# A change to a kernel

A Trainium2 kernel in Tile for eight cores. Each change is traced through the code before it is run; then its result is given, and at the end why.

## The reference

~~~python
import math
import jax, jax.numpy as jnp
from jax import lax
import numpy as np
D_MODEL = 1024
BATCH = 1
SEQ = 256
DEPTH = 2
MIX_WIDTH = D_MODEL
GMLP_WIDTH = MIX_WIDTH // 2
N_GMLP_HEADS = 8
GMLP_HEAD_DIM = GMLP_WIDTH // N_GMLP_HEADS
CHUNK = 128
DIFF_WIDTH = MIX_WIDTH - GMLP_WIDTH
N_DIFF_HEADS = 4
DIFF_V_DIM = DIFF_WIDTH // N_DIFF_HEADS
DIFF_HEAD_DIM = DIFF_V_DIM // 2
BLOCK_Q = 128
IN_WIDTH = 2 * GMLP_WIDTH + 3 * DIFF_WIDTH
D_FF = ((8 * D_MODEL // 3 + 127) // 128) * 128
N_EXPERTS = 8
TOP_K = 2
D_FF_EXPERT = D_FF
N_DENSE = (DEPTH + 1) // 2
N_MOE = DEPTH // 2
N_MOD = 6
EPS = 1e-6
kernel_name = "hybrid_gmlp_diffattn_moe_adaln"
def _rms(x):
    xf = x.astype(jnp.float32)
    return (xf * lax.rsqrt(jnp.mean(xf * xf, axis=-1, keepdims=True) + EPS)).astype(x.dtype)
def rmsnorm(x, g):
    return _rms(x) * g
def swiglu(h, w_gate, w_up, w_down):
    return (jax.nn.silu(h @ w_gate) * (h @ w_up)) @ w_down
def gmlp_mixer(u, v, vnorm_g, w_s, b_s):
    B, S, _ = u.shape
    u = jax.nn.gelu(u)
    v = jax.nn.gelu(v).reshape(B, S // CHUNK, CHUNK, N_GMLP_HEADS, GMLP_HEAD_DIM)
    v = _rms(v) * vnorm_g.reshape(N_GMLP_HEADS, GMLP_HEAD_DIM)
    causal = jnp.tril(jnp.ones((CHUNK, CHUNK), dtype=bool))
    ws = jnp.where(causal[None], w_s, jnp.zeros_like(w_s))
    vm = jnp.einsum('gts,bcsgd->bctgd', ws, v) + b_s.T[:, :, None]
    return u * vm.reshape(B, S, GMLP_WIDTH)
def diff_attention(q, k, v, lam, lam_init, subln_g):
    B, S, H, _, dh = q.shape
    scale = dh ** -0.5
    nb = S // BLOCK_Q
    qb = q.reshape(B, nb, BLOCK_Q, H, 2, dh).transpose(1, 0, 2, 3, 4, 5)
    kpos = jnp.arange(S)
    def block(args):
        qi, i = args
        s = jnp.einsum('bqhmd,bkhmd->bhmqk', qi, k).astype(jnp.float32) * scale
        qpos = i * BLOCK_Q + jnp.arange(BLOCK_Q)
        allowed = kpos[None, :] <= qpos[:, None]
        s = jnp.where(allowed, s, -jnp.inf)
        p = jax.nn.softmax(s, axis=-1)
        a = p[:, :, 0] - lam * p[:, :, 1]
        return jnp.einsum('bhqk,bkhd->bqhd', a.astype(v.dtype), v)
    o = lax.map(block, (qb, jnp.arange(nb)))
    o = o.transpose(1, 0, 2, 3, 4).reshape(B, S, H, v.shape[-1])
    o = _rms(o) * subln_g * (1.0 - lam_init)
    return o.reshape(B, S, H * v.shape[-1])
def moe_swiglu(h, w_router, w_gate, w_up, w_down):
    B, S, D = h.shape
    hf = h.reshape(B * S, D)
    logits = (hf @ w_router).astype(jnp.float32)
    top_v, top_i = lax.top_k(logits, TOP_K)
    top_w = jax.nn.softmax(top_v, axis=-1)
    gates = jnp.sum(jax.nn.one_hot(top_i, N_EXPERTS, dtype=jnp.float32) * top_w[..., None], axis=1)
    gates = gates.astype(h.dtype)
    out = jnp.zeros_like(hf)
    for e in range(N_EXPERTS):
        out = out + gates[:, e:e + 1] * swiglu(hf, w_gate[e], w_up[e], w_down[e])
    return out.reshape(B, S, D)
def setup_float32(seed: int = 0) -> dict:
    key = jax.random.key(0)
    ks = jax.random.split(key, 32)
    f32 = jnp.float32
    nrm = lambda k, shape, s: jax.random.normal(k, shape, f32) * s
    D = D_MODEL
    return {
        "x": nrm(ks[0], (BATCH, SEQ, D), 1.0),
        "c": nrm(ks[1], (BATCH, D), 1.0),
        "w_ada": nrm(ks[2], (DEPTH, D, N_MOD * D), 0.5 * D ** -0.5),
        "b_ada": nrm(ks[3], (DEPTH, N_MOD * D), 0.02),
        "norm1_g": 1.0 + nrm(ks[4], (DEPTH, D), 0.02),
        "norm2_g": 1.0 + nrm(ks[5], (DEPTH, D), 0.02),
        "w_in": nrm(ks[6], (DEPTH, D, IN_WIDTH), D ** -0.5),
        "w_out": nrm(ks[7], (DEPTH, MIX_WIDTH, D), MIX_WIDTH ** -0.5),
        "gmlp_vnorm_g": 1.0 + nrm(ks[8], (DEPTH, GMLP_WIDTH), 0.02),
        "gmlp_ws": nrm(ks[9], (DEPTH, N_GMLP_HEADS, CHUNK, CHUNK), CHUNK ** -0.5),
        "gmlp_bs": 1.0 + nrm(ks[10], (DEPTH, N_GMLP_HEADS, CHUNK), 0.1),
        "lam_q1": nrm(ks[11], (DEPTH, DIFF_HEAD_DIM), 0.1),
        "lam_k1": nrm(ks[12], (DEPTH, DIFF_HEAD_DIM), 0.1),
        "lam_q2": nrm(ks[13], (DEPTH, DIFF_HEAD_DIM), 0.1),
        "lam_k2": nrm(ks[14], (DEPTH, DIFF_HEAD_DIM), 0.1),
        "diff_subln_g": 1.0 + nrm(ks[15], (DEPTH, DIFF_V_DIM), 0.02),
        "ffn_w_gate": nrm(ks[16], (N_DENSE, D, D_FF), D ** -0.5),
        "ffn_w_up": nrm(ks[17], (N_DENSE, D, D_FF), D ** -0.5),
        "ffn_w_down": nrm(ks[18], (N_DENSE, D_FF, D), D_FF ** -0.5),
        "w_router": nrm(ks[19], (N_MOE, D, N_EXPERTS), D ** -0.5),
        "moe_w_gate": nrm(ks[20], (N_MOE, N_EXPERTS, D, D_FF_EXPERT), D ** -0.5),
        "moe_w_up": nrm(ks[21], (N_MOE, N_EXPERTS, D, D_FF_EXPERT), D ** -0.5),
        "moe_w_down": nrm(ks[22], (N_MOE, N_EXPERTS, D_FF_EXPERT, D), D_FF_EXPERT ** -0.5),
        "final_g": 1.0 + nrm(ks[23], (D,), 0.02),
    }
def reference_float32(x, c, w_ada, b_ada, norm1_g, norm2_g, w_in, w_out, gmlp_vnorm_g, gmlp_ws, gmlp_bs,
              lam_q1, lam_k1, lam_q2, lam_k2, diff_subln_g, ffn_w_gate, ffn_w_up, ffn_w_down,
              w_router, moe_w_gate, moe_w_up, moe_w_down, final_g):
    B, S, D = x.shape
    sc = jax.nn.silu(c)
    splits = [GMLP_WIDTH, 2 * GMLP_WIDTH, 2 * GMLP_WIDTH + DIFF_WIDTH, 2 * GMLP_WIDTH + 2 * DIFF_WIDTH]
    for l in range(DEPTH):
        mod = sc @ w_ada[l] + b_ada[l]
        sh1, sc1, g1, sh2, sc2, g2 = [m[:, None, :] for m in jnp.split(mod, N_MOD, axis=-1)]
        h = rmsnorm(x, norm1_g[l]) * (1.0 + sc1) + sh1
        z = h @ w_in[l]
        u_a, v_a, q_b, k_b, v_b = jnp.split(z, splits, axis=-1)
        out_a = gmlp_mixer(u_a, v_a, gmlp_vnorm_g[l], gmlp_ws[l], gmlp_bs[l])
        lam_init = 0.8 - 0.6 * math.exp(-0.3 * l)
        lam = (jnp.exp(jnp.sum((lam_q1[l] * lam_k1[l]).astype(jnp.float32)))
               - jnp.exp(jnp.sum((lam_q2[l] * lam_k2[l]).astype(jnp.float32))) + lam_init)
        q = q_b.reshape(B, S, N_DIFF_HEADS, 2, DIFF_HEAD_DIM)
        k = k_b.reshape(B, S, N_DIFF_HEADS, 2, DIFF_HEAD_DIM)
        v = v_b.reshape(B, S, N_DIFF_HEADS, DIFF_V_DIM)
        out_b = diff_attention(q, k, v, lam, lam_init, diff_subln_g[l])
        y = jnp.concatenate([out_a, out_b], axis=-1) @ w_out[l]
        x = x + g1 * y
        h = rmsnorm(x, norm2_g[l]) * (1.0 + sc2) + sh2
        if l % 2 == 0:
            i = l // 2
            f = swiglu(h, ffn_w_gate[i], ffn_w_up[i], ffn_w_down[i])
        else:
            i = l // 2
            f = moe_swiglu(h, w_router[i], moe_w_gate[i], moe_w_up[i], moe_w_down[i])
        x = x + g2 * f
    return rmsnorm(x, final_g)
_drawn_inputs = setup_float32
def setup_float32(seed=0):
    import zlib
    import numpy as np
    out = dict(_drawn_inputs(seed))
    spreads = {}
    factors = {'norm1_g': 7.039,
     'norm2_g': 3.762,
     'gmlp_vnorm_g': 8.0,
     'lam_q1': 4.446,
     'lam_k1': 4.929,
     'lam_q2': 6.103,
     'lam_k2': 5.383,
     'diff_subln_g': 25.076,
     'final_g': 8.525}
    for name, (base, spread) in spreads.items():
        noise = np.random.default_rng([zlib.crc32(name.encode()), seed]).standard_normal(out[name].shape)
        drawn = base * np.exp(spread * noise) if base else spread * noise
        out[name] = __import__('jax').numpy.asarray(drawn.astype(out[name].dtype))
    for name, factor in factors.items():
        out[name] = (out[name] * factor).astype(out[name].dtype)
    return out
def setup_inputs():
    return {k: jnp.asarray(v).astype(jnp.bfloat16) for k, v in setup_float32(0).items()}
def reference(**inputs):
    out = reference_float32(**{k: v.astype(jnp.float32) for k, v in inputs.items()})
    return jax.tree.map(lambda v: v.astype(jnp.bfloat16), out)
~~~

## The kernel

This version passes the check below. Parts that the changes do not touch are left out, as marked.

~~~python
import math
from concourse import bass, mybir
F32 = mybir.dt.float32
F16 = mybir.dt.float16
BF = mybir.dt.bfloat16
I32 = mybir.dt.int32
ACT = mybir.ActivationFunctionType
ALU = mybir.AluOpType
AX = mybir.AxisListType
ALLC = ("core_a", "core_b", "hbm")
G = [list(range(8))]
EPS = 1e-6
XS = 1.0 / 16.0
HS = 1.0 / 16.0
GC = 2.0 * 0.7978845608028654 * 0.044715
CAP = 96
NF = 22
def input_shard_spec():
    return {
        "w_out": (None, None, ALLC),
        "gmlp_ws": (None, ALLC, None, None),
        "gmlp_bs": (None, ALLC, None),
# ... lines 23 to 31 left out
def kernel(tc, ins, outs):
    nc = tc.nc
    V, S, PE, GP, SY = nc.vector, nc.scalar, nc.tensor, nc.gpsimd, nc.sync
    with tc.sbuf_pool(name="sb", bufs=1) as sb, tc.psum_pool(name="ps", bufs=7) as pp, tc.manual_schedule(engines={mybir.EngineType.PE, mybir.EngineType.SP}):
        S.preload_act_table_set("natural_log_exp_and_others")
        def T(shape, dt, name, tag=None, bufs=None):
            return sb.tile(shape, dt, name=name, tag=tag or name, bufs=bufs or 1)
        def PS(shape=(128, 512), dt=F32):
            return pp.tile(list(shape), dt, name="ps", tag="ps")
        dum = pp.tile([128, 4, 128], F32, name="dum", tag="dum", bufs=1)
        def warm(n):
            for _ in range(n):
                PE.matmul(dum[:], ones_b[:], ones_b[:].unsqueeze(1).broadcast_to([128, 4, 128]), start=True, stop=True)
        def group(dsts, n):
            return tc.collective(replica_groups=G, shared_outs=[d for d in dsts], sems=n)
        def bcast(cc, i, dst, src, pattern="R p f -> S p R f"):
            return cc, cc.sems[i], cc.remote_dma_broadcast_einops(dst, src, remote_sem=cc.sems[i], repeat=pattern), dst
        def a2a(cc, i, dst, src, pattern="R p S f -> S p R f"):
            return cc, cc.sems[i], cc.remote_dma_broadcast_einops(dst, src, remote_sem=cc.sems[i], rearrange=pattern), dst
        def arrive(h):
            cc, sem, inc, dst = h
            cc.wait_inc(sem, inc, acquire=[dst])
        def dep(a, b):
            tc.add_manual_dep(a.ins, b.ins.name, mybir.DependencyInfo(mybir.DependencyClass.Sync, mybir.DependencyReason.DATA), reason="order")
        issued, queue = [], []
        def bulk(out, in_):
            queue.append((out, in_))
        def release(n=None, after=None, back=3):
            for i in range(len(queue) if n is None else n):
                out, in_ = queue.pop(0)
                d = SY.dma_start(out=out, in_=in_)
                if len(issued) >= back:
                    dep(d, issued[-back])
                if i == 0 and after is not None:
                    dep(d, after)
                issued.append(d)
        x_nat = T([128, 2, 1024], BF, "x_nat", "hid1")
        issued.append(SY.dma_start(out=x_nat[:], in_=ins["x"][0].rearrange("(t p) d -> p t d", p=128)))
        spid = SY.partition_id()
        c_sb = T([128, 8], BF, "c_sb")
        S.dma_start(out=c_sb[:], in_=ins["c"][0, :].rearrange("(p j) -> p j", j=8))
# ... lines 73 to 75 left out
        S.dma_start(out=vecb[:], in_=ins["b_ada"][:, :].rearrange("l (k p) -> (l k) p", p=128))
        S.dma_start(out=vecs[0:16, :], in_=ins["norm1_g"][:, :].rearrange("l (k p) -> (l k) p", p=128))
# ... lines 78 to 81 left out
        fgB = T([128, 128], BF, "fgB")
# ... lines 83 to 85 left out
        def load_ada_a(l):
            wada[l] = T([128, 8, 768], BF, f"wada{l}", "wada")
            src = ins["w_ada"][l].rearrange("(p j) f -> p j f", j=8)
            bulk(wada[l][:, :, 0:256], src[:, :, bass.ds(spid * 256, 256)])
        def load_ada_b(l):
            src = ins["w_ada"][l].rearrange("(p j) f -> p j f", j=8)
            for h in (0, 4):
                bulk(wada[l][:, h : h + 4, 256:768], src[:, h : h + 4, bass.ds(spid * 512 + 2048, 512)])
        def load_in(l):
            win[l] = T([128, 8, 512], BF, f"win{l}", "win")
            wv = ins["w_in"][l].rearrange("(k p) f -> p k f", p=128)
            for a, n, src in ((384, 128, (spid // 2) * 128 + 1536), (256, 128, (spid // 2) * 128 + 1024), (64, 64, spid * 64 + 512),
                              (128, 128, (spid // 2) * 128 + 2048), (0, 64, spid * 64)):
                for k in (0, 4) if n == 128 else (0,):
                    e = k + 4 if n == 128 else 8
                    bulk(win[l][:, k:e, a : a + n], wv[:, k:e, bass.ds(src, n)])
        def load_out(l):
            wo[l] = (T([64, 8, 128], BF, f"woa{l}", "woa"), T([128, 4, 128], BF, f"wob{l}", "wob"))
            bulk(wo[l][0][:], ins["w_out"][l, 0:512].rearrange("(h p) f -> p h f", p=64))
            bulk(wo[l][1][:], ins["w_out"][l, 512:1024].rearrange("(h p) f -> p h f", p=128))
# ... lines 106 to 110 left out
        def load_gu(f):
            sl = slice(f * 256, f * 256 + 256)
            for dst, n in ((mg, "moe_w_gate"), (mu, "moe_w_up")):
                for k in (0, 4):
                    bulk(dst[:, k : k + 4, sl], ins[n][0, 0].rearrange("(k p) f -> p k f", p=128)[:, k : k + 4, sl])
# ... lines 116 to 118 left out
        release(11, back=5)
# ... lines 120 to 137 left out
        ident_f = T([128, 128], F32, "ident_f")
# ... lines 139 to 154 left out
        vpid = V.partition_id()
# ... lines 156 to 160 left out
        V.tensor_reduce(out=sel8[:], in_=ident_f[0:64, 0:64].rearrange("p (r e) -> p e r", e=8), axis=AX.X, op=ALU.add)
# ... lines 162 to 174 left out
        vT = T([128, 64], F32, "vT")
        V.tensor_scalar(out=vT[:, 0:16], in0=ps[:, 0:16], scalar1=XS, scalar2=None, op0=ALU.mult)
        ps = PS((128, 96), BF)
        PE.transpose(ps[:], vecb[:], ident_b[0:96, 0:96])
# ... lines 179 to 181 left out
        LNEXP = "natural_log_exp_and_others"
        table = [None]
        def order(a, b):
            tc.add_manual_dep(a.ins, b.ins.name, mybir.DependencyInfo(mybir.DependencyClass.NoSync, mybir.DependencyReason.DATA), reason="order")
        def use_table(name, after):
            table[0] = S.preload_act_table_set(name)
            order(table[0], after)
        def sigmoid_neg(out, in_, scale=1.0, bias=None):
            if bias is None:
                S.activation(out, in_, ACT.Exp, scale=scale)
            else:
                S.activation(out, in_, ACT.Exp, scale=scale, bias=bias)
            S.activation(out, out, ACT.Ln, bias=1.0)
            return S.activation(out, out, ACT.Exp, scale=-1.0)
        def rs_of(out, ssq, n, eps):
            p = out.shape[0]
            a = S.activation(out, ssq, ACT.Ln, scale=1.0 / n, bias=eps[0:p, :])
            if table[0] is not None:
                order(a, table[0])
            return S.activation(out, out, ACT.Exp, scale=-0.5)
        sc0 = T([128, 8], F32, "sc0")
        V.tensor_scalar(out=sc0[:], in0=c_sb[:], scalar1=-40.0, scalar2=None, op0=ALU.max)
        sc_last = sigmoid_neg(sc0[:], sc0[:], -1.0)
        scT = T([128, 8], F16, "scT")
        V.tensor_tensor(out=scT[:], in0=sc0[:], in1=c_sb[:], op=ALU.mult)
        gs1, gs2, shh1, shh2, own, shf2 = [], [], [], [], [], []
        mA = [T([128, 8, 2], F32, f"mA{l}") for l in range(2)]
        mB = [T([128, 8, 4], F32, f"mB{l}") for l in range(2)]
        def modulation(l, part):
            n, o, c = (2, 0, 0) if part == 0 else (4, 2, 16)
            ps = PS((128, 8))
            for i in range(n):
                for j in range(8):
                    PE.matmul(ps[:, i : i + 1], wada[l][:, j, (o + i) * 128 : (o + i + 1) * 128], scT[:, j : j + 1], start=j == 0, stop=j == 7)
            m = T([128, n], F32, f"m{l}{part}")
            op = V.tensor_tensor(out=m[:], in0=ps[:, 0:n], in1=bT[:, bass.ds(vpid * n + (48 * l + c), n)], op=ALU.add)
            return m, op
        def modulation_use(l):
            mf = mA[l][:].rearrange("p r i -> p (r i)")
            g1 = T([128, 8], F32, f"gs1_{l}")
            gi = V.scalar_tensor_tensor(out=g1[:], in0=mf[:, 8:16], scalar=1.0, in1=vT[:, 8 * l : 8 * l + 8], op0=ALU.add, op1=ALU.mult)
            h1 = T([128, 8], F16, f"shh1_{l}")
            V.tensor_copy(h1[:], mf[:, 0:8])
            gs1.append(g1), shh1.append(h1)
            return gi
        def own_cols(l, after=None):
            mf = mB[l][:].rearrange("p r i -> p (r i)")
            g1 = gs1[l]
            g2 = T([128, 8], F32, f"gs2_{l}")
            ow = T([128, 5], F32, f"own{l}")
            ops = [
                V.tensor_copy(ow[:, 0:1], mf[:, bass.ds(vpid, 1)]),
                V.scalar_tensor_tensor(out=g2[:], in0=mf[:, 16:24], scalar=1.0, in1=vT[:, 16 + 8 * l : 24 + 8 * l], op0=ALU.add, op1=ALU.mult),
            ]
            h2 = T([128, 8], F16, f"shh2_{l}")
            ops += [
                V.tensor_copy(h2[:], mf[:, 8:16]),
                V.tensor_copy(ow[:, 1:2], mf[:, bass.ds(vpid + 24, 1)]),
                V.tensor_copy(ow[:, 2:3], g1[:, bass.ds(vpid, 1)]),
                V.tensor_copy(ow[:, 3:4], g2[:, bass.ds(vpid, 1)]),
                V.tensor_copy(ow[:, 4:5], mf[:, bass.ds(vpid + 8, 1)]),
            ]
            if after is not None:
                for o in ops:
                    order(o, after)
            shh2.append(h2), own.append(ow), shf2.append(mf[:, 8:16])
        eps_x = T([128, 1], F32, "eps_x")
        V.memset(eps_x[:], EPS * XS * XS)
        NX = 1024.0 / (XS * XS)
        xT = T([128, 8, 256], BF, "xT", "recv")
        ssq0 = T([128, 2], F32, "ssq0")
        sqj = T([128, 1024], F32, "sqj", "part")
        for t in range(2):
            ps = PS((128, 8, 128), BF)
            for k in range(8):
                PE.transpose(ps[:, k, :], x_nat[:, t, k * 128 : (k + 1) * 128], ident_b[:])
            (V.tensor_copy if t == 0 else S.copy)(xT[:, :, t * 128 : (t + 1) * 128], ps[:])
        m0, m0i = modulation(0, 0)
        release(11, m0i, 5)
        with group([mA[0][:]], 1) as cc:
            arrive(bcast(cc, 0, mA[0][:], m0[:]))
        for t in range(2):
            sqi = S.activation(sqj[:], x_nat[:, t, :], ACT.Square, accum_out=ssq0[:, t : t + 1])
            order(sqi, sc_last)
        x_own = T([128, 256], F32, "x_own")
        V.tensor_copy(x_own[:], xT[:, bass.ds(vpid, 1), :].rearrange("p o t -> p (o t)"))
        rsP = T([128, 2], F32, "rsP")
        rsB = T([128, 256], F32, "rsB")
        rs_of(rsP[:], ssq0[:], NX, eps_x)
        ps = PS((128, 256))
        for t in range(2):
            diag = T([128, 128], F32, "diag", bufs=2)
            V.tensor_scalar(out=diag[:], in0=ident_f[:], scalar1=rsP[:, t : t + 1], scalar2=None, op0=ALU.mult)
            PE.matmul(ps[:, t * 128 : (t + 1) * 128], ones_f[:], diag[:], start=True, stop=True)
        V.tensor_copy(rsB[:], ps[:])
        modulation_use(0)
        xh = T([128, 8, 256], F16, "xh")
        xl = T([128, 8, 256], F16, "xl")
        for k in range(8):
            if k in (0, 3, 6):
                S.activation(xh[:, k, :], xT[:, k, :], ACT.Copy, scale=gs1[0][:, k : k + 1])
            else:
                V.tensor_scalar(out=xh[:, k, :], in0=xT[:, k, :], scalar1=gs1[0][:, k : k + 1], scalar2=None, op0=ALU.mult)
        warm(13)
        for k in range(8):
            xli = V.scalar_tensor_tensor(out=xl[:, k, :], in0=xT[:, k, :], scalar=gs1[0][:, k : k + 1], in1=xh[:, k, :], op0=ALU.mult, op1=ALU.subtract)
        eva = T([64, 8, 256], F16, "eva")
        evb = T([128, 8, 128], F16, "evb")
        wrf = T([128, 8, 8], F32, "wrf")
        nlam = T([128, 2], F32, "nlam")
        wsT = T([128, 2, 128], BF, "wsT")
        def late_constants():
            ps = PS((128, 64), BF)
            PE.transpose(ps[:, 0:20], vecs2[0:20, :], ident_b[0:20, 0:20])
            V.tensor_scalar(out=vT[:, 16:32], in0=ps[:, 0:16], scalar1=XS, scalar2=None, op0=ALU.mult)
            V.tensor_copy(vT[:, 44:46], ps[:, 16:18])
            V.tensor_copy(vT[0:64, 46:48], ps[0:64, 18:20])
# ... lines 299 to 301 left out
            ls = T([128, 2, 2], F32, "ls")
            V.tensor_reduce(out=ls[:], in_=lp[:], axis=AX.X, op=ALU.add)
            le = T([128, 2, 2], F32, "le")
            S.activation(le[:], ls[:], ACT.Exp)
# ... lines 306 to 314 left out
        def gelu(out, x, tmp, clamp, eng=V):
            S.activation(tmp, x, ACT.Square)
            V.scalar_tensor_tensor(out=tmp, in0=tmp, scalar=1.0 / 0.044715, in1=x, op0=ALU.add, op1=ALU.mult)
            if clamp:
                V.tensor_scalar(out=tmp, in0=tmp, scalar1=-40.0 / GC, scalar2=None, op0=ALU.max)
            sigmoid_neg(tmp, tmp, -GC)
            eng.tensor_tensor(out=out, in0=x, in1=tmp, op=ALU.mult)
        bq, bnat = [None, None], [None, None]
        def mixer_bias(l):
            W = win[l]
            bps = PS((128, 8))
            for n, (a, b) in enumerate(((256, 384), (0, 64))):
                for k in range(8):
                    PE.matmul(bps[0 : b - a, n : n + 1], W[:, k, a:b], shh1[l][:, k : k + 1], start=k == 0, stop=k == 7)
            bq[l] = T([128, 2], F32, f"bq{l}")
            V.tensor_scalar(out=bq[l][:, 0:1], in0=bps[:, 0:1], scalar1=0.125, scalar2=None, op0=ALU.mult)
            V.tensor_copy(bq[l][0:64, 1:2], bps[0:64, 1:2])
            shB = T([128, 8, 128], F16, "shB", "t1", 2)
            S.copy(shB[:], shh1[l][:].unsqueeze(2).broadcast_to([128, 8, 128]))
            bn = PS((128, 192))
            for k in range(8):
                PE.matmul(bn[:], shB[:, k, :], W[:, k, 64:256], start=k == 0, stop=k == 7)
            bnat[l] = T([128, 192], F32, f"bnat{l}", "bnat")
            V.tensor_copy(bnat[l][:], bn[:])
        def mixer(l, hook, hook2, hook3):
            W = win[l]
# ... lines 341 to 343 left out
            nat = [PS((128, 192)) for _ in range(2)]
            def qk(i, src):
                for dst, c in ((kp, 384), (qp, 256)):
                    for k in range(8):
                        PE.matmul(dst[:], W[:, k, c : c + 128], src[:, k, :], start=i == 0 and k == 0, stop=i == 1 and k == 7)
# ... lines 349 to 370 left out
            Z = T([128, 2], F32, "Z")
# ... lines 372 to 401 left out
            with group([eva[:], evb[:]], 2) as cc:
# ... lines 403 to 420 left out
                oss = T([128, 1], F32, "oss")
                S.activation(o0[:], oo[:], ACT.Square, accum_out=oss[:])
                rs_of(oss[:], oss[:], 128.0, eps_c)
                on = T([128, 128], F16, "on")
                V.tensor_scalar(out=on[:], in0=oo[:], scalar1=oss[:], scalar2=None, op0=ALU.mult)
                vmp = PS((128, 256))
                for t in range(2):
                    PE.matmul(vmp[0:64, t * 128 : (t + 1) * 128], vn[:, t, :], wsT[:, l, :], start=True, stop=True)
                va = T([64, 2, 128], F32, "va")
                V.scalar_tensor_tensor(
                    out=va[:], in0=vmp[0:64, :].rearrange("p (c t) -> p c t", c=2), scalar=vT[0:64, 46 + l : 47 + l],
                    in1=bsB[:, l, :].unsqueeze(1).broadcast_to([64, 2, 128]), op0=ALU.mult, op1=ALU.add)
                pa = T([64, 256], F16, "pa")
                V.tensor_tensor(out=pa[:], in0=va[:].rearrange("p c t -> p (c t)"), in1=u2[:], op=ALU.mult)
                ha = bcast(cc, 0, eva[:], pa[:])
                hook3()
                tp = PS((128, 128), F16)
# ... lines 438 to 445 left out
            for h in range(8):
                PE.matmul(yp[:], wo[l][0][:, h, :], eva[:, h, :], start=h == 0, stop=False)
            for h in range(4):
                PE.matmul(yp[:], wo[l][1][:, h, :], evb[:, 2 * h : 2 * h + 2, :], start=False, stop=h == 3)
            V.scalar_tensor_tensor(out=x_own[:], in0=yp[:], scalar=own[l][:, 0:1], in1=x_own[:], op0=ALU.mult, op1=ALU.add)
            warm(3)
        stg = T([64, 512], F32, "stg")
        def stats(router=False):
            sq = T([128, 256], F32, "sq")
            S.activation(sq[:], x_own[:], ACT.Square)
            ps = PS((8, 256))
            PE.matmul(ps[:], ones_f[:, 0:8], sq[:], start=True, stop=True)
            last = V.tensor_copy(st[:, 0:256], ps[:])
            if router:
                ps = PS((8, 260))
                PE.matmul(ps[:, 0:256], wro[:], x_own[:], start=True, stop=True)
                S.copy(st[:, 256:512], ps[:, 0:256])
            return (512 if router else 256), last
        def rs_col():
            ps = PS((128, 2))
            for t in range(2):
                PE.matmul(ps[:, t : t + 1], stg[:, t * 128 : (t + 1) * 128], ones8[:, 0:1], start=True, stop=True)
            rs_of(rsP[:], ps[:], NX, eps_x)
        def send_norm(scol, lo):
            with group([xh[:], stg[:]] + ([xl[:]] if lo else []), 3 if lo else 2) as cc:
                hi = T([128, 256], F16, "hi")
                V.tensor_scalar(out=hi[:], in0=x_own[:], scalar1=scol, scalar2=None, op0=ALU.mult)
                hs = [bcast(cc, 0, xh[:], hi[:])]
                n, last = stats()
                hs.append(bcast(cc, 1, stg[:, 0:n], st[:, 0:n], "R e t -> S (R e) t"))
                if lo:
                    lw = T([128, 256], F16, "lw")
                    V.scalar_tensor_tensor(out=lw[:], in0=x_own[:], scalar=scol, in1=hi[:], op0=ALU.mult, op1=ALU.subtract)
                    hs.append(bcast(cc, 2, xl[:], lw[:]))
                for h in hs:
                    arrive(h)
        def norm_rs(col):
            ps = PS((128, 256))
            PE.matmul(ps[:], ones8[:], stg[:, 0:256], start=True, stop=True)
            last = rs_of(rsB[:], ps[:], NX, eps_x)
            if col:
                rs_col()
            return last
        FT = [(0, 128), (128, 128), (256, 96)]
        def ffn_bias():
            bp = PS((128, 8))
            for ft, (o, n) in enumerate(FT):
                for i, w in enumerate((fg, fu)):
                    for k in range(8):
                        PE.matmul(bp[0:n, 2 * ft + i : 2 * ft + i + 1], w[:, k, o : o + n], shh2[0][:, k : k + 1], start=k == 0, stop=k == 7)
            for ft, (o, n) in enumerate(FT):
                V.tensor_copy(bg[0:n, ft, :], bp[0:n, 2 * ft : 2 * ft + 2])
            V.tensor_scalar(out=bg[:, :, 1], in0=bg[:, :, 1], scalar1=HS, scalar2=None, op0=ALU.mult)
        pbis = []
        def hook2_0(pbi):
            pbis.append(pbi)
            own_cols(0, pbi)
            warm(8)
            ffn_bias()
            warm(2)
        def hook2_1(pbi):
            pbis.append(pbi)
            warm(4)
            router_shift()
            warm(3)
        def late_0():
            late_constants()
            release(3)
        def hook3_0():
            release(20)
            warm(8)
        load_in(1)
        for f in range(3):
            load_gu(f)
        load_out(1)
        for f in range(3, NF // 2):
            load_gu(f)
        mixer(0, late_0, hook2_0, hook3_0)
        release(22)
        release(back=5)
        send_norm(own[0][:, 3:4], False)
        warm(4)
        rs2 = T([128, 256], F32, "rs2")
        hid0 = T([128, 3, 256], F16, "hid0", "hs")
        for ft, (o, n) in enumerate(FT):
            ps = PS((128, 2, 256))
            for i, w in enumerate((fg, fu)):
                for k in range(8):
                    PE.matmul(ps[0:n, i, :], w[:, k, o : o + n], xh[:, k, :], start=k == 0, stop=k == 7)
                if ft == 0 and i == 0:
                    use_table("silu_and_others", norm_rs(False))
                    V.tensor_scalar(out=rs2[:], in0=rsB[:], scalar1=HS, scalar2=None, op0=ALU.mult)
            t1 = T([128, 2, 256], F32, "t1", bufs=2)
            V.tensor_tensor(out=t1[0:n, 0], in0=ps[0:n, 0], in1=rsB[0:n], op=ALU.mult)
            sg = T([128, 256], F32, "sg", bufs=2)
            last = S.activation(sg[0:n], t1[0:n, 0], ACT.Silu, bias=bg[0:n, ft, 0:1])
            V.tensor_tensor(out=t1[0:n, 1], in0=ps[0:n, 1], in1=rs2[0:n], op=ALU.mult)
            V.scalar_tensor_tensor(out=hid0[0:n, ft, :], in0=t1[0:n, 1], scalar=bg[0:n, ft, 1:2], in1=sg[0:n], op0=ALU.add, op1=ALU.mult)
        part = T([128, 2, 8, 128], F16, "part")
        recv = T([128, 2, 8, 128], F16, "recv")
        g2s = T([128, 1], F32, "g2s")
        g2i = V.tensor_scalar(out=g2s[:], in0=own[0][:, 1:2], scalar1=1.0 / HS, scalar2=None, op0=ALU.mult)
        use_table(LNEXP, last)
        m1a, _ = modulation(1, 0)
        m1b, _ = modulation(1, 1)
        with group([recv[:], mA[1][:], mB[1][:]], 4) as cc:
            hs = []
            for t in range(2):
                for b in range(0, 8, 4):
                    ps = PS((128, 4, 128))
                    for i in range(4):
                        for ft, (o, n) in enumerate(FT):
                            down = PE.matmul(
                                ps[:, i, :], fd[0:n, ft, (b + i) * 128 : (b + i + 1) * 128], hid0[0:n, ft, t * 128 : (t + 1) * 128],
                                start=ft == 0, stop=ft == 2)
                    last = (V.tensor_copy if b == 0 else S.copy)(part[:, t, b : b + 4, :], ps[:])
                hs.append(a2a(cc, t, recv[:, t], part[:, t]))
            hs.append(bcast(cc, 2, mA[1][:], m1a[:]))
            hs.append(bcast(cc, 3, mB[1][:], m1b[:]))
            for h in hs:
                arrive(h)
        modulation_use(1)
        own_cols(1)
        warm(4)
        ps = PS((128, 256))
        for t in range(2):
            for r in range(8):
                PE.matmul(ps[:, t * 128 : (t + 1) * 128], ident_h[:], recv[:, t, r, :], start=r == 0, stop=r == 7)
            warm(4)
        V.scalar_tensor_tensor(out=x_own[:], in0=ps[:], scalar=g2s[:], in1=x_own[:], op0=ALU.mult, op1=ALU.add)
        md_spec = [(0, 4, "md0"), (4, 5, "fgu"), (9, 3, "fd"), (12, 6, "wada"), (18, 4, "win")]
        mds = [T([128, n, 1024], BF, f"md{a}", tg) for a, n, tg in md_spec]
        for (a, n, _), t in zip(md_spec, mds):
            for o in range(n):
                f = a + o
                bulk(t[:, o], ins["moe_w_down"][0, 0, f * 128 : (f + 1) * 128])
        release(18)
        def mdf(ft):
            for (a, n, _), t in zip(md_spec, mds):
                if a <= ft < a + n:
                    return t[:, ft - a]
        send_norm(own[1][:, 2:3], True)
        lgb = T([128, 8], F32, "lgb")
        wro = T([128, 8], F32, "wro")
        def router_shift():
            order(V.tensor_copy(wrf[:], wr[:]), pbis[-1])
            V.tensor_scalar(out=wro[:], in0=wrf[:, bass.ds(vpid, 1), :].rearrange("p o e -> p (o e)"), scalar1=own[1][:, 3:4], scalar2=None, op0=ALU.mult)
            ps = PS((1, 8))
            for k in range(8):
                PE.matmul(ps[:], shf2[1][:, k : k + 1], wrf[:, k, :], start=k == 0, stop=k == 7)
            lrow = T([1, 8], F32, "lrow")
            V.tensor_copy(lrow[:], ps[:])
            ps = PS((128, 8))
            PE.matmul(ps[:], ones_f[0:1, :], lrow[:], start=True, stop=True)
            V.tensor_copy(lgb[:], ps[:])
        mixer_bias(1)
        warm(2)
        def hook3_1():
            release(2)
            release(back=4)
            warm(9)
        mixer(1, lambda: None, hook2_1, hook3_1)
        xn = T([128, 8, 256], F16, "xn", "xl")
        dg = T([128, 128], F32, "dg", "o0")
        V.tensor_scalar(out=dg[:], in0=ident_f[:], scalar1=own[1][:, 3:4], scalar2=None, op0=ALU.mult)
        with group([stg[:], xn[:]], 2) as cc:
            n, _ = stats(True)
            h0 = bcast(cc, 0, stg[:, 0:n], st[:, 0:n], "R e t -> S (R e) t")
            ps = PS((128, 256))
            for t in range(2):
                PE.matmul(ps[:, t * 128 : (t + 1) * 128], x_own[:, t * 128 : (t + 1) * 128], dg[:], start=True, stop=True)
            hn = T([128, 256], F16, "hi")
            last = S.copy(hn[:], ps[:])
            h1 = bcast(cc, 1, xn[:], hn[:])
            arrive(h0)
            arrive(h1)
        warm(6)
        rs_col()
        ps = PS((128, 2, 8))
        for t in range(2):
            PE.matmul(ps[:, t, :], stg[:, 256 + t * 128 : 256 + (t + 1) * 128], sel8[:], start=True, stop=True)
        lg = T([128, 2, 8], F32, "lg")
        m8 = T([128, 2, 8], F32, "m8")
        lo = T([128, 2, 2], F32, "lo")
        for t in range(2):
            V.scalar_tensor_tensor(out=lg[:, t, :], in0=ps[:, t, :], scalar=rsP[:, t : t + 1], in1=lgb[:], op0=ALU.mult, op1=ALU.add)
            V.max(out=m8[:, t, :], in_=lg[:, t, :])
        warm(3)
        mask = T([128, 2], BF, "mask")
        V.tensor_tensor(out=mask[:], in0=lg[:, :, bass.ds(vpid, 1)].rearrange("p t o -> p (t o)"), in1=m8[:, :, 1], op=ALU.is_ge)
        pos = PS((128, 4))
        PE.matmul(pos[:, 0:1], upper[:], mask[:, 0:1], start=True, stop=True)
        PE.matmul(pos[:, 1:2], upper[:], mask[:, 1:2], start=True, stop=False)
        PE.matmul(pos[:, 1:2], ones_b[:], mask[:, 0:1], start=False, stop=True)
        PE.matmul(pos[:, 2:3], ones_b[:], mask[:, 0:1], start=True, stop=False)
        PE.matmul(pos[:, 2:3], ones_b[:], mask[:, 1:2], start=False, stop=True)
        warm(3)
        posm = T([128, 2], F32, "posm")
        V.tensor_tensor(out=posm[:], in0=pos[:, 0:2], in1=mask[:], op=ALU.mult)
        cnt = T([1, 1], I32, "cnt")
        V.tensor_copy(cnt[:], pos[0:1, 2:3])
        V.tensor_tensor(out=lo[:, :, 0], in0=lg[:, :, bass.ds(vpid, 1)].rearrange("p t o -> p (t o)"), in1=m8[:, :, 0], op=ALU.subtract)
        V.tensor_tensor(out=lo[:, :, 1], in0=m8[:, :, 1], in1=m8[:, :, 0], op=ALU.subtract)
        use_table("silu_and_others", S.activation(lo[:], lo[:], ACT.Exp))
        silu = []
        gate = T([128, 2], F32, "gate")
        V.tensor_scalar(out=gate[:], in0=lo[:, :, 1], scalar1=1.0, scalar2=None, op0=ALU.add)
        V.reciprocal(gate[:], gate[:])
        V.tensor_tensor(out=gate[:], in0=gate[:], in1=lo[:, :, 0], op=ALU.mult)
        shsel = shf2[1]
        def gather(p):
            slots = iota[:, bass.ds(p * CAP, CAP)]
            Pr = T([128, 2, CAP], F16, "Pr")
            Pg = T([128, 2, CAP], F16, "Pg")
            for t in range(2):
                V.tensor_scalar(out=Pr[:, t, :], in0=slots, scalar1=posm[:, t : t + 1], scalar2=rsP[:, t : t + 1], op0=ALU.is_equal, op1=ALU.mult)
            hs = T([128, 8, CAP], F16, "hs")
            for k0 in range(0, 8, 4):
                ps = PS((128, 4, CAP))
                for k in range(4):
                    for t in range(2):
                        PE.matmul(ps[:, k, :], xn[:, k0 + k, t * 128 : (t + 1) * 128], Pr[:, t, :], start=t == 0, stop=t == 1)
                V.tensor_tensor(out=hs[:, k0 : k0 + 4, :], in0=ps[:], in1=shsel[:, k0 : k0 + 4].unsqueeze(2).broadcast_to([128, 4, CAP]), op=ALU.add)
            for t in range(2):
                V.tensor_scalar(out=Pg[:, t, :], in0=slots, scalar1=posm[:, t : t + 1], scalar2=gate[:, t : t + 1], op0=ALU.is_equal, op1=ALU.mult)
            PgT = T([CAP, 256], F16, "PgT")
            ps = PS((128, 256), F16)
            for t in range(2):
                PE.transpose(ps[0:CAP, t * 128 : (t + 1) * 128], Pg[:, t, :], ident_h[:])
            V.tensor_copy(PgT[:], ps[0:CAP, :])
            return hs, PgT, T([128, NF, CAP], F16, "hid", "hid1")
        def gate_up(hs, hid, f, n, fs=None):
            ps = PS((128, 2, n, CAP))
            for j in range(n):
                for i, w in enumerate((mg, mu)):
                    for k in range(8):
                        PE.matmul(ps[:, i, j, :], w[:, k, bass.ds((f + j) * 128, 128)], hs[:, k, :], start=k == 0, stop=k == 7)
            sg = T([128, 2, CAP], F32, "sgm", "sg", 2)
            silu.append(S.activation(sg[:, 0:n], ps[:, 0], ACT.Silu))
            V.scalar_tensor_tensor(out=hid[:, bass.ds(f, n), :], in0=ps[:, 1], scalar=HS, in1=sg[:, 0:n], op0=ALU.mult, op1=ALU.mult)
        def down(hid, d, n, first=None, middle=None):
            ps = PS((128, n, CAP))
            if first:
                first()
            for i in range(n):
                for ft in range(NF):
                    if middle and i == n - 1 and ft == NF // 2:
                        middle()
                    PE.matmul(ps[:, i, :], mdf(ft)[:, bass.ds((d + i) * 128, 128)], hid[:, ft, :], start=ft == 0, stop=ft == NF - 1)
            oT = T([128, 3, CAP], F16, "oT", bufs=2)
            S.copy(oT[:, 0:n], ps[:])
            return oT
        def turn(oT, n):
            ps = PS((128, 3, 128), F16)
            for i in range(n):
                PE.transpose(ps[0:CAP, i, :], oT[:, i, :], ident_h[:])
            osel = T([CAP, 3, 128], F16, "osl", bufs=2)
            V.tensor_copy(osel[:, 0:n], ps[0:CAP, 0:n])
            return osel
        dg2 = T([128, 128], F16, "dg2")
        V.tensor_scalar(out=dg2[:], in0=ident_f[:], scalar1=own[1][:, 1:2], scalar2=1.0 / HS, op0=ALU.mult, op1=ALU.mult)
        fgS = T([128, 128], F32, "fgS", "oo")
        V.tensor_scalar(out=fgS[:], in0=fgB[:], scalar1=XS, scalar2=None, op0=ALU.mult)
        hs, PgT, hid = gather(0)
        for f in range(0, NF, 2):
            gate_up(hs, hid, f, 2)
        use_table(LNEXP, silu[-1])
        osel = [None] * 8
        oT = [None] * 8
        def turn_all(d, n):
            o = turn(oT[d], n)
            for i in range(n):
                osel[d + i] = o[:, i, :]
        def scatter_all(d, n):
            for i in range(d, d + n):
                ps = PS((128, 2, 128))
                PE.matmul(ps[:], osel[i], PgT[:], start=True, stop=True)
                (S.copy if i % 2 else V.tensor_copy)(part[:, :, i, :], ps[:])
        oT[0] = down(hid, 0, 3)
        oT[3] = down(hid, 3, 3, middle=lambda: turn_all(0, 3))
        oT[6] = down(hid, 6, 1, lambda: scatter_all(0, 3), lambda: turn_all(3, 3))
        oT[7] = down(hid, 7, 1, lambda: scatter_all(3, 3), lambda: turn_all(6, 1))
        scatter_all(6, 1)
        turn_all(7, 1)
        scatter_all(7, 1)
        table_main = table[0]
        count = nc.values_load(cnt[0:1, 0:1], min_val=0, max_val=256)
        with tc.If(count > CAP):
            with tc.For_i(1, 3, 1) as p:
                hs, PgT, hid = gather(p)
                use_table("silu_and_others", silu[-1])
                with tc.For_i(0, NF, 1) as f:
                    gate_up(hs, hid, f, 1)
                with tc.For_i(0, 8, 1) as d:
                    one = turn(down(hid, d, 1), 1)
                    ps = PS((128, 2, 128))
                    PE.matmul(ps[:], one[:, 0, :], PgT[:], start=True, stop=True)
                    dst = part[:, :, bass.ds(d, 1), :].rearrange("p t o x -> p t (o x)")
                    V.tensor_tensor(out=dst, in0=ps[:], in1=dst, op=ALU.add)
            use_table(LNEXP, silu[-1])
        table[0] = table_main
        with group([recv[:]], 2) as cc:
            hs = [a2a(cc, t, recv[:, t], part[:, t]) for t in range(2)]
            for h in hs:
                arrive(h)
        yn = T([128, 2, 65], F32, "yn")
        yg = T([128, 2, 8, 65], F32, "yg", "eva")
        ynh = yn[:].bitcast(F16)
        ygh = yg[:].bitcast(F16)
        o_sb = T([128, 2, 8, 128], BF, "o_sb", "xh")
        with group([yg[:]], 2) as cc:
            hs = []
            fxs = [PS((128, 128)) for _ in range(2)]
            for t in range(2):
                PE.matmul(fxs[t][:], x_own[:, t * 128 : (t + 1) * 128], ident_f[:], start=True, stop=False)
            warm(4)
            for t in range(2):
                fx = fxs[t]
                for r in range(8):
                    PE.matmul(fx[:], recv[:, t, r, :], dg2[:], start=False, stop=r == 7)
                fj = T([128, 128], F32, "diag", bufs=2)
                S.activation(fj[:], fx[:], ACT.Square, accum_out=yn[:, t, 64:65])
                V.tensor_tensor(out=ynh[:, t, 0:128], in0=fx[:], in1=fgS[:], op=ALU.mult)
                hs.append(bcast(cc, t, yg[:, t], yn[:, t]))
            for h in hs:
                arrive(h)
        fs = T([128, 2], F32, "fs")
        for t in range(2):
            V.tensor_reduce(out=fs[:, t : t + 1], in_=yg[:, t, :, 64], axis=AX.X, op=ALU.add)
            rs_of(fs[:, t : t + 1], fs[:, t : t + 1], NX, eps_x)
            src = ygh[:, t, :, 0:128]
            if t == 0:
                V.tensor_scalar(out=o_sb[:, t], in0=src, scalar1=fs[:, t : t + 1], scalar2=None, op0=ALU.mult)
            else:
                V.tensor_scalar(out=o_sb[:, t, 0:5], in0=src[:, 0:5], scalar1=fs[:, t : t + 1], scalar2=None, op0=ALU.mult)
                S.activation(o_sb[:, t, 5:8], src[:, 5:8], ACT.Copy, scale=fs[:, t : t + 1])
            SY.dma_start(out=outs[0][0, t * 128 : (t + 1) * 128, :], in_=o_sb[:, t].rearrange("p r d -> p (r d)"))
~~~

## The check

Each version is built for the chip and then run in the instruction-level simulator with its race detector on. The run must end, and the outputs must be finite and agree with the reference within bounds. A version can fail by a data race, a semaphore race, a deadlock, NaN or inf, wrong values, a read of memory that it has not written, or a refusal by the build. The simulator fills memory that was never written with NaN and refuses most reads of bytes that still belong to an earlier tile. Tile gives a tile its slot at its first write; tiles of one tag take their slots in the order in which the code first writes them, while other ready work may be reordered; a deadlock over slots is found when the kernel is built.

## Change 1, to the kernel above

~~~diff
--- before.py
+++ after.py
@@ -224,27 +224,25 @@
             V.tensor_copy(h1[:], mf[:, 0:8])
             gs1.append(g1), shh1.append(h1)
             return gi
-        def own_cols(l, after=None):
+        def own_first(l):
+            ow = T([128, 5], F32, f"own{l}")
+            own.append(ow)
+            return V.tensor_copy(ow[:, 2:3], gs1[l][:, bass.ds(vpid, 1)])
+        def own_cols(l, after):
             mf = mB[l][:].rearrange("p r i -> p (r i)")
-            g1 = gs1[l]
+            ow = own[l]
             g2 = T([128, 8], F32, f"gs2_{l}")
-            ow = T([128, 5], F32, f"own{l}")
-            ops = [
+            h2 = T([128, 8], F16, f"shh2_{l}")
+            for o in (
                 V.tensor_copy(ow[:, 0:1], mf[:, bass.ds(vpid, 1)]),
                 V.scalar_tensor_tensor(out=g2[:], in0=mf[:, 16:24], scalar=1.0, in1=vT[:, 16 + 8 * l : 24 + 8 * l], op0=ALU.add, op1=ALU.mult),
-            ]
-            h2 = T([128, 8], F16, f"shh2_{l}")
-            ops += [
                 V.tensor_copy(h2[:], mf[:, 8:16]),
                 V.tensor_copy(ow[:, 1:2], mf[:, bass.ds(vpid + 24, 1)]),
-                V.tensor_copy(ow[:, 2:3], g1[:, bass.ds(vpid, 1)]),
                 V.tensor_copy(ow[:, 3:4], g2[:, bass.ds(vpid, 1)]),
                 V.tensor_copy(ow[:, 4:5], mf[:, bass.ds(vpid + 8, 1)]),
-            ]
-            if after is not None:
-                for o in ops:
-                    order(o, after)
-            shh2.append(h2), own.append(ow), shf2.append(mf[:, 8:16])
+            ):
+                order(o, after)
+            shh2.append(h2), shf2.append(mf[:, 8:16])
         eps_x = T([128, 1], F32, "eps_x")
         V.memset(eps_x[:], EPS * XS * XS)
         NX = 1024.0 / (XS * XS)
@@ -475,10 +473,11 @@
                 hs.append(bcast(cc, 1, stg[:, 0:n], st[:, 0:n], "R e t -> S (R e) t"))
                 if lo:
                     lw = T([128, 256], F16, "lw")
-                    V.scalar_tensor_tensor(out=lw[:], in0=x_own[:], scalar=scol, in1=hi[:], op0=ALU.mult, op1=ALU.subtract)
+                    last = V.scalar_tensor_tensor(out=lw[:], in0=x_own[:], scalar=scol, in1=hi[:], op0=ALU.mult, op1=ALU.subtract)
                     hs.append(bcast(cc, 2, xl[:], lw[:]))
                 for h in hs:
                     arrive(h)
+            return last
         def norm_rs(col):
             ps = PS((128, 256))
             PE.matmul(ps[:], ones8[:], stg[:, 0:256], start=True, stop=True)
@@ -499,6 +498,7 @@
         pbis = []
         def hook2_0(pbi):
             pbis.append(pbi)
+            own_first(0)
             own_cols(0, pbi)
             warm(8)
             ffn_bias()
@@ -522,7 +522,8 @@
             load_gu(f)
         mixer(0, late_0, hook2_0, hook3_0)
         release(22)
-        release(back=5)
+        release(8, back=5)
+        release()
         send_norm(own[0][:, 3:4], False)
         warm(4)
         rs2 = T([128, 256], F32, "rs2")
@@ -565,7 +566,7 @@
             for h in hs:
                 arrive(h)
         modulation_use(1)
-        own_cols(1)
+        own_first(1)
         warm(4)
         ps = PS((128, 256))
         for t in range(2):
@@ -584,7 +585,7 @@
             for (a, n, _), t in zip(md_spec, mds):
                 if a <= ft < a + n:
                     return t[:, ft - a]
-        send_norm(own[1][:, 2:3], True)
+        own_cols(1, send_norm(own[1][:, 2:3], True))
         lgb = T([128, 8], F32, "lgb")
         wro = T([128, 8], F32, "wro")
         def router_shift():
@@ -601,13 +602,13 @@
         mixer_bias(1)
         warm(2)
         def hook3_1():
-            release(2)
-            release(back=4)
+            release()
             warm(9)
         mixer(1, lambda: None, hook2_1, hook3_1)
         xn = T([128, 8, 256], F16, "xn", "xl")
         dg = T([128, 128], F32, "dg", "o0")
-        V.tensor_scalar(out=dg[:], in0=ident_f[:], scalar1=own[1][:, 3:4], scalar2=None, op0=ALU.mult)
+        dgi = V.tensor_scalar(out=dg[:], in0=ident_f[:], scalar1=own[1][:, 3:4], scalar2=None, op0=ALU.mult)
+        order(dgi, pbis[-1])
         with group([stg[:], xn[:]], 2) as cc:
             n, _ = stats(True)
             h0 = bcast(cc, 0, stg[:, 0:n], st[:, 0:n], "R e t -> S (R e) t")
@@ -619,7 +620,7 @@
             h1 = bcast(cc, 1, xn[:], hn[:])
             arrive(h0)
             arrive(h1)
-        warm(6)
+        warm(4)
         rs_col()
         ps = PS((128, 2, 8))
         for t in range(2):
@@ -703,9 +704,9 @@
             V.tensor_copy(osel[:, 0:n], ps[0:CAP, 0:n])
             return osel
         dg2 = T([128, 128], F16, "dg2")
-        V.tensor_scalar(out=dg2[:], in0=ident_f[:], scalar1=own[1][:, 1:2], scalar2=1.0 / HS, op0=ALU.mult, op1=ALU.mult)
+        order(V.tensor_scalar(out=dg2[:], in0=ident_f[:], scalar1=own[1][:, 1:2], scalar2=1.0 / HS, op0=ALU.mult, op1=ALU.mult), pbis[-1])
         fgS = T([128, 128], F32, "fgS", "oo")
-        V.tensor_scalar(out=fgS[:], in0=fgB[:], scalar1=XS, scalar2=None, op0=ALU.mult)
+        order(V.tensor_scalar(out=fgS[:], in0=fgB[:], scalar1=XS, scalar2=None, op0=ALU.mult), pbis[-1])
         hs, PgT, hid = gather(0)
         for f in range(0, NF, 2):
             gate_up(hs, hid, f, 2)
@@ -728,6 +729,7 @@
         scatter_all(6, 1)
         turn_all(7, 1)
         scatter_all(7, 1)
+        warm(4)
         table_main = table[0]
         count = nc.values_load(cnt[0:1, 0:1], min_val=0, max_val=256)
         with tc.If(count > CAP):
@@ -748,35 +750,33 @@
             hs = [a2a(cc, t, recv[:, t], part[:, t]) for t in range(2)]
             for h in hs:
                 arrive(h)
-        yn = T([128, 2, 65], F32, "yn")
-        yg = T([128, 2, 8, 65], F32, "yg", "eva")
-        ynh = yn[:].bitcast(F16)
-        ygh = yg[:].bitcast(F16)
+        yn = T([128, 2, 130], F16, "yn")
+        yg = T([128, 2, 8, 130], F16, "yg", "eva")
         o_sb = T([128, 2, 8, 128], BF, "o_sb", "xh")
         with group([yg[:]], 2) as cc:
             hs = []
             fxs = [PS((128, 128)) for _ in range(2)]
             for t in range(2):
                 PE.matmul(fxs[t][:], x_own[:, t * 128 : (t + 1) * 128], ident_f[:], start=True, stop=False)
-            warm(4)
             for t in range(2):
                 fx = fxs[t]
                 for r in range(8):
                     PE.matmul(fx[:], recv[:, t, r, :], dg2[:], start=False, stop=r == 7)
                 fj = T([128, 128], F32, "diag", bufs=2)
-                S.activation(fj[:], fx[:], ACT.Square, accum_out=yn[:, t, 64:65])
-                V.tensor_tensor(out=ynh[:, t, 0:128], in0=fx[:], in1=fgS[:], op=ALU.mult)
+                S.activation(fj[:], fx[:], ACT.Square, accum_out=yn[:, t, 128:130].bitcast(F32))
+                V.tensor_tensor(out=yn[:, t, 0:128], in0=fx[:], in1=fgS[:], op=ALU.mult)
                 hs.append(bcast(cc, t, yg[:, t], yn[:, t]))
             for h in hs:
                 arrive(h)
         fs = T([128, 2], F32, "fs")
+        red = []
         for t in range(2):
-            V.tensor_reduce(out=fs[:, t : t + 1], in_=yg[:, t, :, 64], axis=AX.X, op=ALU.add)
+            red.append(V.tensor_reduce(out=fs[:, t : t + 1], in_=yg[:, t, :, 128:130].bitcast(F32), axis=AX.XY, op=ALU.add))
+        for t in range(2):
             rs_of(fs[:, t : t + 1], fs[:, t : t + 1], NX, eps_x)
-            src = ygh[:, t, :, 0:128]
-            if t == 0:
-                V.tensor_scalar(out=o_sb[:, t], in0=src, scalar1=fs[:, t : t + 1], scalar2=None, op0=ALU.mult)
-            else:
-                V.tensor_scalar(out=o_sb[:, t, 0:5], in0=src[:, 0:5], scalar1=fs[:, t : t + 1], scalar2=None, op0=ALU.mult)
-                S.activation(o_sb[:, t, 5:8], src[:, 5:8], ACT.Copy, scale=fs[:, t : t + 1])
+            src = yg[:, t, :, 0:128]
+            n = 8 if t == 0 else 5
+            order(V.tensor_scalar(out=o_sb[:, t, 0:n], in0=src[:, 0:n], scalar1=fs[:, t : t + 1], scalar2=None, op0=ALU.mult), red[1])
+            if n < 8:
+                S.activation(o_sb[:, t, n:8], src[:, n:8], ACT.Copy, scale=fs[:, t : t + 1])
             SY.dma_start(out=outs[0][0, t * 128 : (t + 1) * 128, :], in_=o_sb[:, t].rearrange("p r d -> p (r d)"))
~~~

### Trace

1. The hunks, in order.
 - `own_cols` is split. `own_first(l)` creates `own{l}` and writes column 2. `own_cols(l, after)` writes columns 0, 1, 3, 4, `gs2_{l}` and `shh2_{l}`.
 - `send_norm` returns `last`.
 - `hook2_0` calls `own_first(0)` and then `own_cols(0, pbi)`.
 - After `release(22)`: `release(8, back=5)` and `release()`.
 - Layer 1: `own_first(1)` stays at the old place, and `own_cols(1, ...)` moves behind `send_norm`.
 - `hook3_1`: a single `release()`.
 - `dgi`, `dg2` and `fgS` are ordered after `pbis[-1]`.
 - `warm(6)` becomes `warm(4)`, one `warm(4)` is added before `tc.If`, and one is removed from the last group.
 - `yn` and `yg` become F16 with 130 columns, and the sum of squares sits in a bitcast pair.
 - The tail: both reductions come first, the reduction uses `AX.XY`, and the scalings are ordered after `red[1]`.

2. Are the lists indexed correctly? `own` gets its entry 0 in `hook2_0` and its entry 1 at `own_first(1)`. `ow = own[l]` finds both. `shh2` and `shf2` are appended once per layer. The local `g1` is gone from `own_cols`, and no remaining line there reads it. Closed.

3. Who writes `own[1]` before each read? `send_norm(own[1][:, 2:3], True)` reads column 2, written by `own_first(1)` from `gs1[1]`, which `modulation_use(1)` appended just before. Column 3 is read in `router_shift` and by `dgi`, column 1 by `dg2`, and column 0 in the printed end of `mixer(1)`. All of these are traced after `own_cols(1, ...)`. `shf2[1]` is read in `router_shift` and at `shsel`, also later. `mixer_bias(1)` reads `shh1[1]`, from `modulation_use`. The unprinted mixer lines also follow `own_cols`. Tile tracks the data edges, so no read is early.

4. The operands of the later `own_cols(1)`: `mB[1]` arrives in the recv group, and nothing printed writes it again. `vT[:, 24:32]` was written by `late_constants` as part of 16:32, in mixer 0. The tags `gs2_1` and `shh2_1` have one tile each. No stale slot.

5. Does `send_norm` always return a value? With `lo` False, `n, last = stats()` gives the copy into `st`. With `lo` True, the `lw` instruction replaces it. Both are Vector instructions. `order(o, after)` places the `own_cols` instructions behind `lw`, and `lw` reads `x_own`, `own[1][:, 2:3]` and `hi`, none written by `own_cols`. No cycle.

6. Can `release(8, back=5)` pop an empty queue? Before `load_in(1)` two releases pop 22, so at least 22 entries were queued; call them X. `load_in(1)` adds 2+2+1+2+1 = 8, `load_gu` adds 11 x 4 = 44, and `load_out(1)` adds 2: 54. The later pops are 3 + 20 + 22 = 45. The remainder is X + 54 - 22 - 45 = X - 13, at least 9. Eight pops fit unless an unprinted line releases more. `release()` takes the rest, with the range fixed at the call.

7. Layer 1: `md_spec` queues 4+5+3+6+4 = 22 and `release(18)` leaves 4. The old hook issued 2 and then 2; the new one issues 4. Each depends on `issued[-3]`, an earlier DMA on SP, so the edge points backwards. The last four write the tile with tag `win`, at the same place in the SP order as before, and `bulk` order is unchanged. No new slot cycle.

8. The orders on `pbis[-1]`: `hook2_1` has appended the layer-1 `pbi` before `dgi`, `dg2` and `fgS` are traced. The edges go from later to earlier instructions. `dg` shares tag `o0` and `fgS` shares `oo`, both mixer tiles whose accessors do not depend on `dgi`. The creation of `pbi` is not printed, but it precedes all of these. No cycle.

9. The warm calls write only `dum`, which has its own tag and bank. The open sums in `fxs` (start=True, stop=False) are in other banks, so a `first_mm` in `dum` never touched their bits, and removing it changes nothing. The added `warm(4)` stands outside the `If`.

10. Tile `yg`: 2 x 8 x 130 x 2 = 4160 bytes, against 2 x 8 x 65 x 4 = 4160 before. Tile `yn` is 520 bytes in both. The accumulator pair starts at byte 260t + 256, i.e. 256 and 516, both multiples of 4, as the Trainium skill's SBUF page requires for an fp32 operand. `yn[:, t, 128:130].bitcast(F32)` is one fp32 per partition, so the accumulation stays in fp32. Columns 0:128 are the old `ynh` bytes. All 130 are written before `bcast`, whose pattern maps `[128,130]` to `[128,8,130]`.

11. Reduction: `yg[:, t, :, 128:130].bitcast(F32)` is `[128, 8, 1]` with step 65 fp32. `AX.XY` sums 8 x 1 values into `fs[:, t:t+1]`. These are the words the old `yg[:, t, :, 64]` named. Value unchanged.

12. Does the F16 view expose a NaN? The remote copy now names the fp32 sum as two F16 elements. Its low half is nearly arbitrary, so over 2048 sums some halves have an all-ones F16 exponent, about one in 32. The old F32 view was free of this, because finite F16 pairs never form an fp32 NaN. No arithmetic instruction reads those halves as F16: the scaling reads 0:128 only. A plain copy moves bytes. Only a finiteness test applied to the transfer by dtype would object, and no printed line shows one. This stays a residual risk.

13. The tail orders: the scaling of t = 0 waits behind `red[1]`, which needs only the arrivals, both already awaited. `rs_of` on column 0 and the reduction into column 1 touch different columns. For t = 0, n = 8; for t = 1, columns 0:5 and 5:8 cover all eight. Each store follows its own writes.

14. The moved reads, queue counts and new views all close, and no fault is established. The riskiest new access is the F16 broadcast of the fp32 sum. `yg[:, t, :, 128:130].bitcast(F32)` restores it bit for bit. The forecast is a pass, with NaN on the way as the main alternative.

Verdict before the run: it passes the check (chance of passing: 77 in 100).

### Result

The version produced NaN or inf.

~~~text
concourse.bass_interp.WorkerFailure: Worker process crashed during simulation: 1 (exit code 1), 2 (exit code 1), 3 (exit code 1), 6 (exit code 1), 7 (exit code 1), 8 (exit code 1)
Worker 1 raised bass_rust.NonfiniteError: yn_2189 has 8 nan elements, 0.04807692307692308%
(The other workers' errors are in this exception's `raised`, and on stderr.)
~~~

## Trying a fix

Step 12 found this: 8 NaN at 0.04807692307692308% means 16640 elements, 128 x 130, one broadcast's `yn[:, t]` read as F16. The transfer must name the sum of squares as one F32; restoring F32 tiles with F16 views does that while all the change's orders stay.

~~~diff
--- before.py
+++ after.py
@@ -751,6 +751,8 @@
             for h in hs:
                 arrive(h)
-        yn = T([128, 2, 130], F16, "yn")
-        yg = T([128, 2, 8, 130], F16, "yg", "eva")
+        yn = T([128, 2, 65], F32, "yn")
+        yg = T([128, 2, 8, 65], F32, "yg", "eva")
+        ynh = yn[:].bitcast(F16)
+        ygh = yg[:].bitcast(F16)
         o_sb = T([128, 2, 8, 128], BF, "o_sb", "xh")
         with group([yg[:]], 2) as cc:
@@ -764,6 +766,6 @@
                     PE.matmul(fx[:], recv[:, t, r, :], dg2[:], start=False, stop=r == 7)
                 fj = T([128, 128], F32, "diag", bufs=2)
-                S.activation(fj[:], fx[:], ACT.Square, accum_out=yn[:, t, 128:130].bitcast(F32))
-                V.tensor_tensor(out=yn[:, t, 0:128], in0=fx[:], in1=fgS[:], op=ALU.mult)
+                S.activation(fj[:], fx[:], ACT.Square, accum_out=yn[:, t, 64:65])
+                V.tensor_tensor(out=ynh[:, t, 0:128], in0=fx[:], in1=fgS[:], op=ALU.mult)
                 hs.append(bcast(cc, t, yg[:, t], yn[:, t]))
             for h in hs:
@@ -772,8 +774,8 @@
         red = []
         for t in range(2):
-            red.append(V.tensor_reduce(out=fs[:, t : t + 1], in_=yg[:, t, :, 128:130].bitcast(F32), axis=AX.XY, op=ALU.add))
+            red.append(V.tensor_reduce(out=fs[:, t : t + 1], in_=yg[:, t, :, 64], axis=AX.X, op=ALU.add))
         for t in range(2):
             rs_of(fs[:, t : t + 1], fs[:, t : t + 1], NX, eps_x)
-            src = yg[:, t, :, 0:128]
+            src = ygh[:, t, :, 0:128]
             n = 8 if t == 0 else 5
             order(V.tensor_scalar(out=o_sb[:, t, 0:n], in0=src[:, 0:n], scalar1=fs[:, t : t + 1], scalar2=None, op0=ALU.mult), red[1])
~~~

The broadcast now reads finite F32 words: a finite F16 high half cannot give an all-ones F32 exponent, and the sum is a real F32. The tiles keep 520 and 4160 bytes, and all four view forms passed before the change. What remains is a fault the crash hid, in the tail's orders on `red[1]` or in the simulation after the first broadcast. The traced edges all point backwards, so that risk is small. Chance of passing: 91 in 100.

The patched version passed the check.

The run confirms that naming the transfer as F32 ends the report, with the change's orders and `own_cols` split kept; it was not run on a chip. The same bytes are sent and summed, so the patch only quiets the check. It gives up the F16 declaration, the bitcast pair and `AX.XY`. Bitcasting just the two `bcast` operands to F32 is another place to mend, which no run tested.

## Why change 1 failed

The deciding rule comes from the stated check and the message: a NaN seen through the dtype of a `repeat=` broadcast's source fails the run, though no arithmetic reads the bytes in that dtype. The 16640 elements of the message are the full 130 columns of `yn[:, t]`, and only the `bcast` names those together. Before the change the F32 declaration of `yn` and `yg` protected these lines.

On a chip nothing would be harmed: the transfer is a same-dtype copy, the sum is read back as F32 and the scaling reads only 0:128, so only the checker objects.

The trace in hindsight. Step 12 found the place and then dismissed it with "Only a finiteness test applied to the transfer by dtype would object, and no printed line shows one". That assumed the checker looks only at arithmetic, while the stated check fails a version by NaN or inf without that limit.

Its own rate should have decided the forecast. With 128 sums in a slice, the chance that none looks NaN or inf is roughly (31/32)^128, under 2 percent, and 16 such slices exist over eight cores. Calling this "a residual risk" was wrong.

The byte counts of step 10 and the bit-for-bit restoration of step 14 are true, but they speak of the bytes and not of the dtype in which the broadcast is tested. Step 14 named the F16 broadcast as the riskiest access and still concluded "no fault is established" and forecast a pass; that conclusion was false.

Step 13 called both arrivals "already awaited". By default `cc.wait_inc` only declares the count and holds no engine: the reads of `yg[:, t]` are what wait, so `red[1]` makes the scaling of t = 0 wait for the second arrival too. That costs no correctness and has no part in the failure.

To carry over. When a change retypes a buffer that packs fp32 words beside F16 data, check the dtype of every operand that covers the packed words, a broadcast's source included, because this simulator tested the broadcast's finiteness by that dtype. Name the words as F32 where they are moved; declaring the tile F32 and viewing the F16 part is one way, and it works because finite F16 pairs cannot look like an fp32 NaN.
